# A change to a kernel

A Trainium2 kernel in Tile. Each change is traced through the code before it is run; then its result is given, and at the end why.

## The inputs

From the reference program:

~~~python
D_MODEL = 1024
BATCH = 1
SEQ = 512
DEPTH = 1
N_META = 16
CONV_WIDTH = D_MODEL
CONV_KERNEL = 31
RWKV_HEAD = 64
RWKV_HEADS = D_MODEL // RWKV_HEAD
RWKV_WIDTH = RWKV_HEADS * RWKV_HEAD
DECAY_LORA = 64
ICLR_LORA = 64
GATE_LORA = 160
D_FF = 2816
FFN_KERNEL = 3
ALPHA = (2.0 * DEPTH) ** 0.25
BETA = (8.0 * DEPTH) ** -0.25
LN_EPS = 1e-5
GN_EPS = 64e-5
N_RWKV_COLS = 3 * RWKV_WIDTH + DECAY_LORA + ICLR_LORA + GATE_LORA
N_IN = 2 * CONV_WIDTH + N_RWKV_COLS + 2 * D_MODEL
kernel_name = "hybrid_conformer_rwkv7_gated_deepnorm"
_first_inputs = setup_inputs
_narrow_inputs = setup_inputs
~~~

The reference program's inputs, by name, type and shape:

~~~text
x: float32 [1, 512, 1024]
meta_tokens: float32 [16, 1024]
ln_in_g: float32 [1024]
ln_in_b: float32 [1024]
w_in: float32 [1, 1024, 7456]
b_gate: float32 [1, 2048]
conv_dw: float32 [1, 31, 1024]
conv_dw_b: float32 [1, 1024]
conv_ln_g: float32 [1, 1024]
conv_ln_b: float32 [1, 1024]
w_conv_out: float32 [1, 1024, 1024]
rwkv_mu: float32 [1, 3360]
w0: float32 [1, 1024]
w_decay_up: float32 [1, 64, 1024]
a0: float32 [1, 1024]
a_up: float32 [1, 64, 1024]
g_up: float32 [1, 160, 1024]
k_k: float32 [1, 1024]
k_a: float32 [1, 1024]
r_k: float32 [1, 16, 64]
lnx_g: float32 [1, 1024]
lnx_b: float32 [1, 1024]
w_rwkv_out: float32 [1, 1024, 1024]
w_o: float32 [1, 1024, 1024]
ln1_g: float32 [1, 1024]
ln1_b: float32 [1, 1024]
ffn_up: float32 [1, 1024, 5632]
ffn_dw: float32 [1, 3, 5632]
ffn_down: float32 [1, 2816, 1024]
ln2_g: float32 [1, 1024]
ln2_b: float32 [1, 1024]
~~~

## The kernel

This version passes the check below. Parts that the changes do not touch are left out, as marked.

~~~python
from contextlib import ExitStack, nullcontext
from itertools import chain as chain_, cycle
import numpy as np
import concourse.bass as bass
import concourse.tile as tile
from concourse import mybir
from concourse.masks import make_identity
from concourse._compat import with_exitstack
F32 = mybir.dt.float32
F32R = mybir.dt.float32r
AF = mybir.ActivationFunctionType
ALU = mybir.AluOpType
PSUM = bass.MemoryType.PSUM
DRAM = bass.MemoryType.DRAM
P = 128
D = 1024
NK = D // P
SEQ = 512
NMETA = 16
T = SEQ + NMETA
HD = 64
NH = 16
NCH = 9
OFF = 64 - NMETA
DFF = 2816
NF = DFF // P
KC = 31
Q0 = 14
NQ = T - Q0
HALF = ((0, 272), (272, 528))
QH = ((14, 272), (272, 528))
C_RW = 2048
C_R, C_K, C_V = C_RW, C_RW + 1024, C_RW + 2048
C_LORA = C_RW + 3072
C_GA = C_LORA + 288
C_GB = C_GA + 1024
ALPHA = 2.0 ** 0.25
LN_EPS = 1e-5
GN_EPS = 64e-5
EXPM05 = float(np.exp(-0.5))
BACK = 3000
NKEEP = 6
GW = 132
SCHEDULE = ("G0 K0 P0 T0 G1 S01 K1 P1 C0 K2 F0 G2 S12 K3 P2 C1 G3 F1 K4 S23 G4 P3 C2 F2 A S34 K5 P4 C3 F3 G5 S4 A "
            "T5 K6 P5 G6 C4 F4 S56 P6 C5 K7 F5 G7 S67 A A A P7 C6 F6 S7 A A C7 A A N A A A A H A A A F7")
@with_exitstack
def hybrid_block(ctx: ExitStack, tc: tile.TileContext, a, out, dbg=None):
    nc = tc.nc
    V, S, G, TE = nc.vector, nc.scalar, nc.gpsimd, nc.tensor
    def dump(name, ap):
        if dbg is not None and name in dbg:
            nc.sync.dma_start(out=dbg[name], in_=ap)
    def pool(stack, name, side, **kw):
        return stack.enter_context(tc.tile_pool(name=name, bufs=1, side=side, reuse_waits="tile", **kw))
    front = tc.high_priority
    def back():
        return tc.high_priority(offset=-BACK)
    def behind(ins, first, why):
        tc.add_manual_dep(ins.ins, first.ins.name, mybir.DependencyInfo(mybir.DependencyClass.NoSync,
                                                                mybir.DependencyReason.DATA), reason=why)
    cp = pool(ctx, "const", "left")
    dr = ctx.enter_context(tc.tile_pool(name="scratch", bufs=1, space=DRAM))
# ... lines 63 to 66 left out
    def bank(tag, bufs):
        return psp.tile([P, 512], F32, name="ps_" + tag, tag=tag, bufs=bufs)
    gbank = lambda: bank("g", 3)
    xbank = lambda: bank("x", 2)
    abank = lambda: bank("a", 2)
    mbank = lambda: bank("m", 1)
    ident = cp.tile([P, P], F32, name="ident")
    make_identity(nc, ident)
    eps_ln = cp.tile([P, 1], F32, name="eps_ln")
    G.memset(eps_ln, LN_EPS)
    eps_gn = cp.tile([P, 1], F32, name="eps_gn")
    G.memset(eps_gn, GN_EPS)
    ones_d = cp.tile([P, P], F32, name="ones_d")
    G.memset(ones_d, 1.0 / D)
    bones = cp.tile([P, P], F32, name="bones")
# ... lines 82 to 84 left out
    e2 = cp.tile([P, 2], F32, name="e2")
# ... lines 86 to 88 left out
    cmask = cp.tile([P, P], F32, name="cmask")
# ... lines 90 to 95 left out
    smask = cp.tile([P, NCH, 65], F32, name="smask")
    G.memset(smask, 1.0)
    G.memset(smask[:, :, 0:1], 0.0)
    w0_init = cp.tile([32, 16], F32, name="w0_init")
    V.tensor_tensor(out=w0_init, in0=ident[0:32, 0:16], in1=ident[0:32, 16:32], op=ALU.add)
    prm = cp.tile([P, 128 + 27 + 31 * 8 + 3 * 44], F32, name="prm")
    names = ["w0", "a0", "k_k", "k_a", "r_k", "lnx_g", "lnx_b", "conv_dw_b",
             "conv_ln_g", "conv_ln_b", "ln1_g", "ln1_b"]
    col = {n: 43 + 8 * i for i, n in enumerate(names)}
    C_MU, C_BG, C_CW, C_FW = 16, 139, 155, 155 + 248
    hhi = hp.tile([P, NK, T], F32R, name="hhi")
    hlo = hp.tile([P, NK, T], F32R, name="hlo")
    def pcol(c, j=0, n=1):
        return prm[:, c + j:c + j + n]
    def par(name, j):
        return prm[:, col[name] + j:col[name] + j + 1]
    def split(dst_hi, dst_lo, src, hi_engine="s"):
        if hi_engine == "s":
            S.copy(out=dst_hi, in_=src)
        else:
            V.tensor_copy(out=dst_hi, in_=src)
        V.tensor_tensor(out=dst_lo, in0=src, in1=dst_hi.bitcast(F32), op=ALU.subtract)
    def wraw(raw_ap, shape, after=None):
        raw = wp.tile(shape, F32, name="wr", tag="wr", bufs=2)
        load = nc.sync.dma_start(out=raw, in_=raw_ap)
        if after is not None:
            behind(load, after, "weights behind the input")
        return raw
    def wparts(raw, shape, wpool, bufs=2):
        hi = wpool.tile(shape, F32R, name="wh", tag="wh", bufs=bufs)
        lo = wpool.tile(shape, F32R, name="wl", tag="wl", bufs=bufs)
        first = S.copy(out=hi, in_=raw)
        V.tensor_tensor(out=lo, in0=raw, in1=hi.bitcast(F32), op=ALU.subtract)
        return hi, lo, first
    def wsplit(raw_ap, shape, wpool, bufs=2):
        with front():
            return wparts(wraw(raw_ap, shape), shape, wpool or wp, bufs)[:2]
    def wcols(dram, c0):
        return dram[:, c0:c0 + P].rearrange("(k p) n -> p k n", p=P)
    def wload(dram, c0, wpool=None, bufs=2):
        return wsplit(wcols(dram, c0), [P, NK, P], wpool, bufs)
    hold = []
    def gemm(ps, w, xh, xl, sl, nk=NK):
        wh, wl = w
        for k in range(nk):
            first = TE.matmul(ps, wh[:, k, :], xh(k, sl), start=(k == 0), stop=False)
            if k == 0 and hold:
                behind(first, hold[-1], "work kept for the norm's waits")
            TE.matmul(ps, wl[:, k, :], xh(k, sl), start=False, stop=False)
            TE.matmul(ps, wh[:, k, :], xl(k, sl), start=False, stop=(k == nk - 1))
    def gemms(jobs, xh, xl, nk=NK):
        for k in range(nk):
            for ps, (wh, wl), sl in jobs:
                TE.matmul(ps, wh[:, k, :], xh(k, sl), start=(k == 0), stop=False)
                TE.matmul(ps, wl[:, k, :], xh(k, sl), start=False, stop=False)
                TE.matmul(ps, wh[:, k, :], xl(k, sl), start=False, stop=(k == nk - 1))
    turn, turn_a = cycle((gbank, xbank, gbank, xbank, gbank)), cycle((gbank, abank, gbank, abank, gbank))
    obank = lambda: next(turn)()
    cbank = lambda: next(turn_a)()
# ... lines 155 to 157 left out
    drv = cp.tile([P, 8 * 7 + 27 + 248 + 16 + 120], F32, name="drv")
    D_NKK, D_HKK, D_HKA, D_FKA, D_HW0, D_HA0 = (8 * i for i in range(6))
    D_OMU, D_HCW, D_HBG, D_SCW = 56, 83, 331, 347
    def dcol(c, j=0, n=1):
        return drv[:, c + j:c + j + n]
    def derive(dst, src, n, mul, add=0.0):
        V.tensor_scalar(out=drv[:, dst:dst + n], in0=prm[:, src:src + n], scalar1=mul, scalar2=add,
                        op0=ALU.mult, op1=ALU.add)
    ctx_a1, ctx_a2 = ExitStack(), ExitStack()
    sp = pool(ctx_a2, "scan", "left")
    c_dr = dr.tile([NK, P, NQ], F32, name="c_dr")
    o_dr = dr.tile([NK, P, NQ], F32, name="o_dr")
    g_dr = dr.tile([2 * NK, P, NQ], F32, name="g_dr")
    ya_dr = dr.tile([NK, P, NQ], F32, name="ya_dr")
    def shifted_half(dst, off, w, mi, hf, rows=P):
        t0, t1 = HALF[hf]
        if hf == 0:
            G.memset(dst[:, 0:off + 1], 0.0)
        pt = gbank()
        n = t1 - t0
        gemm(pt[:, :n], w, hh, hl, slice(t0, t1))
        m = n if t1 < T else n - 1
        with front():
            S.activation(out=dst[:rows, off + t0 + 1:off + t0 + 1 + m], in_=pt[:rows, :m], func=AF.Copy,
                         scale=prm[:rows, C_MU + mi:C_MU + mi + 1])
# ... lines 183 to 185 left out
    def shifted_gemm(dst, off, w, mi, rows=P):
        for hf in range(2):
            shifted_half(dst, off, w, mi, hf, rows)
    lwp = sp.tile([P, T], F32R, name="lwp")
    lap = sp.tile([P, T], F32R, name="lap")
    lg0h = sp.tile([P, T], F32R, name="lg0h")
    lg0l = sp.tile([P, T], F32R, name="lg0l")
    lg1p = sp.tile([96, T], F32R, name="lg1p")
    ctx_l = ExitStack()
    lp = pool(ctx_l, "lora", "right")
    lx = lp.tile([P, T], F32, name="lx")
    lg0 = lp.tile([P, T], F32, name="lg0")
    lg1 = lp.tile([32, T], F32, name="lg1")
    with tc.tile_pool(name="start", bufs=1, side="right", reuse_waits="tile") as st:
        prow = [st.tile([P, P], F32, name=f"prow{i}") for i in range(6)]
        xt = []
        def load_x(i):
            n = NMETA if i == 0 else P
            x_t = st.tile([P, D], F32, name=f"x_t{i}")
            src = a["meta_tokens"] if i == 0 else a["x"][0, (i - 1) * P:i * P, :]
            xt.append((x_t, n))
            return nc.sync.dma_start(out=x_t[:n], in_=src)
        with front():
            for i in range(3):
                xdma = load_x(i)
            vec = lambda n: (a[n] if len(a[n].shape) == 1 else a[n][0]).rearrange("(r p) -> r p", p=P)
            mu = a["rwkv_mu"][0]
            nc.scalar.dma_start(out=prow[0][0:8, :], in_=vec("ln_in_g"))
# ... lines 214 to 220 left out
        wr_.append(wraw(wcols(w_in, C_LORA + P), [P, NK, P], xdma))
        for i, n in enumerate(names):
            src = a[n][0].rearrange("(r q) n -> r (q n)", q=2) if n == "r_k" else vec(n)
            G.dma_start(out=prow[1][8 * i:8 * i + 8, :], in_=src)
        G.dma_start(out=prow[1][96:112, :], in_=vec("b_gate"))
# ... lines 226 to 230 left out
        G.dma_start(out=prow[5][0:44, :], in_=fw[88:132])
        def load_params(i, c0, n):
            pt = mbank()
            TE.transpose(pt[:, 0:n], prow[i][0:n, :], ident[0:n, 0:n])
            V.tensor_copy(out=prm[:, c0:c0 + n], in_=pt[:, 0:n])
        def norm(x_t, n):
            stt = st.tile([P, 2, 6], F32, name="stt", bufs=5)
            for i in range(2):
                V.bn_stats(out=stt[:n, i, :], in_=x_t[:n, 512 * i:512 * i + 512])
            mv = st.tile([P, 2], F32, name="mv", bufs=5)
            V.bn_aggr(out=mv[:n], in_=stt[:n])
            rs = st.tile([P, 1], F32, name="rs", bufs=5)
            root = S.activation(out=rs[:n], in_=mv[:n, 1:2], func=AF.Sqrt, bias=eps_ln[:n])
            V.reciprocal(out=rs[:n], in_=rs[:n])
            V.tensor_scalar(out=x_t[:n], in0=x_t[:n], scalar1=mv[:n, 0:1], scalar2=rs[:n],
                            op0=ALU.subtract, op1=ALU.mult)
            return root
        def to_channels(hf):
            t0, t1 = HALF[hf]
            for c in range(NK):
                pt = gbank()
                cols = 0
                for x_t, n in xt[0:3] if hf == 0 else xt[3:5]:
                    TE.transpose(pt[:, cols:cols + n], x_t[0:n, c * P:(c + 1) * P], ident[0:n, 0:n])
                    cols += n
                hf_t = st.tile([P, 272], F32, name="hf_t", bufs=3)
                S.activation(out=hf_t[:, :cols], in_=pt[:, :cols], func=AF.Identity,
                             scale=prm[:, c:c + 1], bias=prm[:, 8 + c:9 + c])
                split(hhi[:, c, t0:t1], hlo[:, c, t0:t1], hf_t[:, :cols], "s")
        with front():
            for x_t, n in xt[0:3]:
                root = norm(x_t, n)
# ... lines 263 to 278 left out
        shifted_gemm(lg1, 0, wload(w_in, C_LORA + 2 * P), 26, 32)
        c0 = 43
        for i, n in ((1, 112), (2, 128), (3, 120), (4, 88), (5, 44)):
            load_params(i, c0, n)
            c0 += n
        dump("hhi", hhi.bitcast(F32))
        dump("hlo", hlo.bitcast(F32))
# ... lines 286 to 309 left out
    wul = [sp.tile([P, 2, P], F32R, name=f"wul{i}") for i in range(2)]
# ... lines 311 to 313 left out
    def rkv(p):
        k = ra.tile([P, OFF + T], F32, name="k", bufs=2)
        v = ra.tile([P, 64 + OFF + T], F32, name="v", bufs=2)
        r = ra.tile([P, OFF + T], F32, name="r", bufs=2)
        for i, (dst, c, off) in enumerate(((k, C_K, OFF), (v, C_V, OFF + 64), (r, C_R, OFF))):
            shifted_gemm(dst, off, wload(w_in, c + P * p), p + (8, 16, 0)[i])
        return r, k, v
    def prep(p, r, k, v):
        wur = ra.tile([P, 2, P], F32, name="wur", bufs=1)
        for i, n in enumerate(("w_decay_up", "a_up")):
            for r0 in (0, 64):
                nc.sync.dma_start(out=wur[r0:r0 + 64, i, :], in_=a[n][0, :, P * p:P * p + P])
        wuh = ra.tile([P, 2, P], F32R, name="wuh", bufs=1)
        wl_p = wul[p % 2]
        S.copy(out=wuh, in_=wur)
        for i, rw in enumerate((slice(0, 64), slice(64, 128))):
            G.tensor_tensor(out=wl_p[rw, i, :], in0=wur[rw, i, :], in1=wuh[rw, i, :].bitcast(F32), op=ALU.subtract)
        E = ra.tile([P, NCH, 65], F32, name="E")
        cum = ra.tile([P, NCH, 65], F32, name="cum")
        Ei = ra.tile([P, NCH, 65], F32, name="Ei")
        th = ra.tile([P, OFF + T], F32, name="th")
        G.memset(E, 0.0)
        G.memset(th[:, 0:OFF], 0.0)
        for hf, (t0, t1) in enumerate(HALF):
            n = t1 - t0
            pt = abank()
            TE.matmul(pt[:, :n], wuh[:, 0, :], lwp[:, t0:t1], start=True, stop=False)
            TE.matmul(pt[:, :n], wl_p[:, 0, :], lwp[:, t0:t1], start=False, stop=True)
            if hf == 0:
                S.activation(out=E[:, 0, 65 - NMETA:65], in_=pt[:, 0:NMETA], func=AF.Tanh, scale=0.5,
                             bias=dcol(D_HW0, p))
                S.activation(out=E[:, 1:5, 1:65], in_=pt[:, NMETA:272].rearrange("p (c t) -> p c t", t=64),
                             func=AF.Tanh, scale=0.5, bias=dcol(D_HW0, p))
            else:
                S.activation(out=E[:, 5:9, 1:65], in_=pt[:, 0:256].rearrange("p (c t) -> p c t", t=64),
                             func=AF.Tanh, scale=0.5, bias=dcol(D_HW0, p))
            pt = abank()
            TE.matmul(pt[:, :n], wuh[:, 1, :], lap[:, t0:t1], start=True, stop=False)
            TE.matmul(pt[:, :n], wl_p[:, 1, :], lap[:, t0:t1], start=False, stop=True)
            S.activation(out=th[:, OFF + t0:OFF + t1], in_=pt[:, :n], func=AF.Tanh, scale=0.5,
                         bias=dcol(D_HA0, p))
        S.activation(out=E[:, :, 1:65], in_=E[:, :, 1:65], func=AF.Copy, scale=-0.5 * EXPM05, bias=-0.5 * EXPM05)
        V.tensor_tensor_scan(out=cum.rearrange("p c t -> p (c t)"), data0=smask.rearrange("p c t -> p (c t)"),
                             data1=E.rearrange("p c t -> p (c t)"), initial=0.0, op0=ALU.mult, op1=ALU.add)
        S.activation(out=E, in_=cum, func=AF.Exp)
        S.activation(out=Ei, in_=cum, func=AF.Exp, scale=-1.0)
        lc = sp.tile([P, NCH], F32, name="lc", bufs=2)
        V.tensor_copy(out=lc, in_=E[:, :, 64])
        AR = sp.tile([P, NCH, P], F32, name="AR", bufs=2)
        BK = ra.tile([P, NCH, P], F32, name="BK", bufs=1)
        c3 = lambda x: x.rearrange("p (c t) -> p c t", t=64)
        r3, k3, th3 = c3(r), c3(k), c3(th)
        V.scalar_tensor_tensor(out=AR[:, :, 0:64], in0=k3, scalar=dcol(D_NKK, p), in1=E[:, :, 0:64],
                               op0=ALU.mult, op1=ALU.mult)
        V.tensor_tensor(out=AR[:, :, 64:128], in0=r3, in1=E[:, :, 1:65], op=ALU.mult)
        V.scalar_tensor_tensor(out=BK[:, :, 0:64], in0=th3, scalar=1.0, in1=k3, op0=ALU.add, op1=ALU.mult)
        V.scalar_tensor_tensor(out=BK[:, :, 0:64], in0=BK[:, :, 0:64], scalar=dcol(D_HKK, p),
                               in1=Ei[:, :, 1:65], op0=ALU.mult, op1=ALU.mult)
        sq = ra.tile([P, 640], F32, name="sq", tag="tmp", bufs=2)[:, 0:OFF + T]
        S.activation(out=sq, in_=k, func=AF.Square, scale=par("k_k", p))
        S.activation(out=th, in_=th, func=AF.Identity, scale=dcol(D_HKA, p), bias=dcol(D_FKA, p))
        V.tensor_tensor(out=BK[:, :, 64:128], in0=k3, in1=th3, op=ALU.mult)
        rk = ra.tile([P, 640], F32, name="rk", tag="tmp", bufs=2)[:, 0:OFF + T]
        V.scalar_tensor_tensor(out=c3(rk), in0=r3, scalar=par("r_k", p), in1=BK[:, :, 64:128],
                               op0=ALU.mult, op1=ALU.mult)
        V.tensor_tensor(out=BK[:, :, 64:128], in0=BK[:, :, 64:128], in1=Ei[:, :, 1:65], op=ALU.mult)
        pm = mbank()
        toks = [(0, 66)] + [(64 + P * i, 64 + P * i + P) for i in range(4)]
        for i, (t0, t1) in enumerate(toks):
            TE.matmul(pm[0:t1 - t0, 2 * i:2 * i + 2], sq[:, t0:t1], e2, start=True, stop=True)
        nsc = ra.tile([P, 5, 2], F32, name="nsc", bufs=2)
        V.tensor_scalar(out=nsc[0:66, 0, :], in0=pm[0:66, 0:2], scalar1=1e-24, scalar2=None, op0=ALU.max)
        V.tensor_scalar(out=nsc[:, 1:5, :], in0=pm[:, 2:10].rearrange("p (c h) -> p c h", h=2),
                        scalar1=1e-24, scalar2=None, op0=ALU.max)
        V.reciprocal(out=nsc[0:66, 0, :], in_=nsc[0:66, 0, :])
        V.reciprocal(out=nsc[:, 1:5, :], in_=nsc[:, 1:5, :])
        nsb = ra.tile([P, 640], F32, name="nsb", tag="tmp", bufs=2).rearrange("p (c h n) -> p c h n", h=2, n=HD)
        S.copy(out=nsb[0:66, 0], in_=nsc[0:66, 0, :].unsqueeze(2).broadcast_to([66, 2, HD]))
        S.copy(out=nsb[:, 1:5], in_=nsc[:, 1:5, :].unsqueeze(3).broadcast_to([P, 4, 2, HD]))
        for g0, g1, c0, c1 in ((0, 3, 0, 5), (3, 5, 5, NCH)):
            pt = abank()
            for i in range(g0, g1):
                t0, t1 = toks[i]
                TE.transpose(pt[:, t0 - 64 * c0:t1 - 64 * c0], nsb[0:t1 - t0, i].rearrange("p h n -> p (h n)"),
                             ident[0:t1 - t0, 0:t1 - t0])
            V.tensor_tensor(out=BK[:, c0:c1, 0:64], in0=BK[:, c0:c1, 0:64],
                            in1=pt[:, 0:64 * (c1 - c0)].rearrange("p (c t) -> p c t", t=64), op=ALU.mult)
        bv = sp.tile([P, NQ], F32, name="bv", bufs=2)
        for t0, t1 in QH:
            pt = abank()
            n = t1 - t0
            TE.matmul(pt[:, :n], bones, rk[:, OFF + t0:OFF + t1], start=True, stop=True)
            V.tensor_tensor(out=bv[:, t0 - Q0:t1 - Q0], in0=pt[:, :n], in1=v[:, 64 + OFF + t0:64 + OFF + t1],
                            op=ALU.mult)
        Gt = sp.tile([P, 2, NCH, GW], F32, name="Gt", bufs=2)
        G.memset(Gt.rearrange("p h c (two x) -> p (h c two) x", two=2)[:, :, 64:66], 0.0)
        for c0, c1 in ((0, 1), (1, 5), (5, 9)):
            pts = [abank(), abank()]
            for c in range(c0, c1):
                for h in range(2):
                    o = pts[h][:, P * (c - c0):P * (c - c0 + 1)]
                    TE.matmul(o, BK[64 * h:64 * h + 64, c, :], AR[64 * h:64 * h + 64, c, :], start=True, stop=True)
            for h in range(2):
                V.tensor_tensor(out=Gt[:, h, c0:c1, :].rearrange("p c (two x) -> p c two x", two=2)[:, :, :, 0:64],
                                in0=pts[h][:, 0:P * (c1 - c0)].rearrange("p (c two t) -> p c two t", two=2, t=64),
                                in1=cmask.rearrange("p (two t) -> p two t", two=2).unsqueeze(1).broadcast_to(
                                    [P, c1 - c0, 2, 64]), op=ALU.mult)
        for c in range(1, NCH):
            S.activation(out=AR[:, c, :], in_=AR[:, c, :], func=AF.Copy, scale=lc[:, c - 1:c])
        BT = sp.tile([P, NCH, P], F32, name="BT", bufs=2)
        UV = sp.tile([P, NCH, P], F32, name="UV", bufs=2)
        G.memset(UV[0:64], 0.0)
        for c0, c1 in ((0, 1), (1, 5), (5, 9)):
            pt = abank()
            for c in range(c0, c1):
                TE.transpose(pt[:, P * (c - c0):P * (c - c0 + 1)], BK[:, c, :], ident)
            S.copy(out=BT[:, c0:c1, :], in_=pt[:, 0:P * (c1 - c0)].rearrange("p (c x) -> p c x", x=P))
            pt = abank()
            for c in range(c0, c1):
                TE.transpose(pt[:, P * (c - c0):P * (c - c0 + 1)], v[:, 64 * c:64 * c + P], ident)
            S.copy(out=UV[64:128, c0:c1, :], in_=pt[64:128, 0:P * (c1 - c0)].rearrange("p (c x) -> p c x", x=P))
        return dict(p=p, AR=AR, G=Gt, BT=BT, UV=UV, lc=lc, bv=bv)
    a21 = sp.tile([P, 4, P], F32, name="a21")
    t22 = sp.tile([P, 4, P], F32, name="t22")
    G.memset(a21, 0.0)
    G.memset(t22, 0.0)
    def solve(pr, extra=()):
        Gt = pr["G"]
        dA = dr.tile([2, 16, 32, 32], F32, name="dA", bufs=2)
        dB = dr.tile([16, 32, 32], F32, name="dB", bufs=2)
        dA0 = dr.tile([2, 16, 16], F32, name="dA0", bufs=2)
        dT = dr.tile([2, 16, 32, 32], F32, name="dT", bufs=2)
        dT0 = dr.tile([32, 16], F32, name="dT0", bufs=2)
        blk = [slice(0, 32), slice(32, 64)]
        for h in range(2):
            hc = slice(8 * h, 8 * h + 8)
            for b in range(2):
                nc.sync.dma_start(out=dA[b, hc].rearrange("c s t -> s c t"), in_=Gt[blk[b], h, 1:9, blk[b]])
            nc.scalar.dma_start(out=dB[hc].rearrange("c s t -> s c t"), in_=Gt[blk[0], h, 1:9, blk[1]])
        G.dma_start(out=dA0.rearrange("h s t -> s h t"), in_=Gt[OFF:64, :, 0, OFF:64])
        L = sp.tile([P, 32, 32], F32, name="L")
        W = sp.tile([P, 8, 32], F32, name="W")
        L0 = sp.tile([32, 16, 16], F32, name="L0")
        W0 = sp.tile([32, 16], F32, name="W0")
        a21s = sp.tile([P, 4, 32], F32, name="a21s", tag="s22", bufs=2)
        for q in range(4):
            nc.sync.dma_start(out=L[32 * q:32 * q + 32].rearrange("p s t -> p (s t)"),
                              in_=dA.rearrange("b c s t -> (b c) (s t)"))
        nc.scalar.dma_start(out=a21s, in_=dB.rearrange("(u i) s t -> (i s) u t", i=4))
        for h in range(2):
            G.dma_start(out=L0[16 * h:16 * h + 16].rearrange("p s t -> p (s t)"),
                        in_=dA0[h].rearrange("s t -> (s t)").unsqueeze(0).broadcast_to([16, 256]))
        for i in range(4):
            S.copy(out=a21[32 * i:32 * i + 32, :, 32 * i:32 * i + 32], in_=a21s[32 * i:32 * i + 32])
        G.memset(W, 0.0)
        w_flat = W.rearrange("p j t -> p (j t)")
        for q in range(4):
            G.memset(w_flat[32 * q:32 * q + 32, q:q + 36 * 7 + 1:36], 1.0)
        G.tensor_copy(out=W0, in_=w0_init)
        tmp = sp.tile([P, 96], F32, name="stmp")
        def step(s):
            nj, m = s // 4 + 1, 31 - s
            if nj == 1:
                yield V.scalar_tensor_tensor(out=W[:, 0, s + 1:32], in0=L[:, s, s + 1:32], scalar=W[:, 0, s:s + 1],
                                             in1=W[:, 0, s + 1:32], op0=ALU.mult, op1=ALU.add)
                return
            tv = tmp[:, 0:nj * m].rearrange("p (j t) -> p j t", t=m)
            yield V.tensor_tensor(out=tv, in0=L[:, s, s + 1:32].unsqueeze(1).broadcast_to([P, nj, m]),
                                  in1=W[:, 0:nj, s:s + 1].broadcast_to([P, nj, m]), op=ALU.mult)
            yield V.tensor_tensor(out=W[:, 0:nj, s + 1:32], in0=W[:, 0:nj, s + 1:32], in1=tv, op=ALU.add)
        def small():
            for s in range(15):
                yield V.scalar_tensor_tensor(out=W0[:, s + 1:16], in0=L0[:, s, s + 1:16], scalar=W0[:, s:s + 1],
                                             in1=W0[:, s + 1:16], op0=ALU.mult, op1=ALU.add)
        between, prev = chain_(small(), extra), None
        for s in range(31):
            for ins in step(s):
                if prev is not None:
                    behind(ins, prev, "work between dependent steps")
                prev = next(between, None)
        for _ in between:
            pass
        G.dma_start(out=dT0, in_=W0)
        for q in range(4):
            (nc.sync, nc.scalar)[q % 2].dma_start(out=dT.rearrange("b c j t -> (b c) j t")[:, q::4, :],
                                                  in_=W[32 * q:32 * q + 32])
        return dT, dT0
    def merge(pr, dT, dT0):
        Gt = pr["G"]
        blk = [slice(0, 32), slice(32, 64)]
        t11 = sp.tile([P, 4, 32], F32, name="t11")
        t22s = sp.tile([P, 4, 32], F32, name="t22s", tag="s22", bufs=2)
        nc.sync.dma_start(out=t11, in_=dT[0].rearrange("(u i) j t -> (i j) u t", i=4))
        nc.scalar.dma_start(out=t22s, in_=dT[1].rearrange("(u i) j t -> (i j) u t", i=4))
        for h in range(2):
            for b in range(2):
                nc.sync.dma_start(out=Gt[blk[b], h, 1:9, blk[b]],
                                  in_=dT[b, 8 * h:8 * h + 8].rearrange("c j t -> j c t"))
        G.dma_start(out=Gt[OFF:64, :, 0, OFF:64], in_=dT0.rearrange("(h j) t -> j h t", h=2))
        t11n = sp.tile([P, 4, 32], F32, name="t11n")
        V.transpose(out=t11n.rearrange("p u t -> p (u t)"), in_=t11.rearrange("p u t -> p (u t)"))
        for i in range(4):
            S.copy(out=t22[32 * i:32 * i + 32, :, 32 * i:32 * i + 32], in_=t22s[32 * i:32 * i + 32])
        pt = mbank()
        for u in range(4):
            TE.matmul(pt[:, 32 * u:32 * u + 32], a21[:, u, :], t11n[:, u, :], start=True, stop=True)
        pp = sp.tile([P, 4, 32], F32, name="pp")
        S.copy(out=pp, in_=pt[:, 0:P].rearrange("p (u t) -> p u t", t=32))
        pt = mbank()
        for u in range(4):
            TE.matmul(pt[0:32, P * u:P * u + P], pp[:, u, :], t22[:, u, :], start=True, stop=True)
        S.copy(out=Gt[0:32, :, 1:9, 32:64], in_=pt[0:32, :].rearrange("p (h c t) -> p h c t", h=2, t=32))
    Rz = [sp.tile([P, P], F32, name=f"Rz{i}") for i in range(2)]
    Sb = [sp.tile([P, P], F32, name=f"Sb{i}") for i in range(2)]
    for t_ in Rz + Sb:
        G.memset(t_, 0.0)
    def chain(pr):
        Y = sp.tile([P, 5, P], F32, name="Y", bufs=2)
        G.memset(Y[0:64, 0, :], 0.0)
        mm = lambda o, l, r, start: TE.matmul(o, l, r, start=start, stop=True, skip_group_check=True)
        Gt, UV, lc = pr["G"], pr["UV"], pr["lc"]
        half = [slice(0, 64), slice(64, 128)]
        at = lambda i, h: slice(P * i + 64 * h, P * i + 64 * h + 64)
        def keys(X, c, start):
            for h in range(2):
                mm(X[0:66, at(0, h)], Gt[:, h, c, 0:66], UV[:, c, half[h]], start and h == 0)
        X = xbank()
        keys(X, 0, True)
        for c in range(NCH):
            y0 = 0 if c % 2 == 1 else 64
            yo = Y[y0:y0 + 64, (c + 1) // 2, :]
            if c > 0:
                mm(X[:, 0:P], pr["AR"][:, c, :], Sb[(c - 1) % 2], False)
                keys(X, c, False)
            R = Rz[c % 2]
            S.copy(out=R[0:64, :], in_=X[0:64, 0:P])
            for h in range(2):
                mm(X[0:66, at(1, h)], Gt[:, h, c, 0:66], R[:, half[h]], False)
            S.copy(out=UV[0:64, c, :], in_=X[0:64, P:2 * P])
            if c < NCH - 1:
                Xn = xbank()
                mm(Xn[:, 2 * P:3 * P], pr["BT"][:, c, :], UV[:, c, :], True)
                for h in range(2):
                    o, n = Sb[c % 2][half[h], half[h]], Xn[half[h], at(2, h)]
                    if c == 0:
                        S.copy(out=o, in_=n)
                    else:
                        V.scalar_tensor_tensor(out=o, in0=Sb[(c - 1) % 2][half[h], half[h]],
                                               scalar=lc[half[h], c - 1:c], in1=n, op0=ALU.mult, op1=ALU.add)
            for h in range(2):
                mm(X[:, at(0, h)], Gt[:, h, c, 2:130], UV[:, c, half[h]], c == 0 and h == 0)
            S.copy(out=yo, in_=X[64:128, 0:P])
            X = Xn
        return Y
    def finish(pr, Y):
        p = pr["p"]
        ng = 5 * 2
        yv = Y.rearrange("p s (h n) -> p (s h) n", n=HD)
        bs = sp.tile([P, ng, 2, 3], F32, name="gbs", bufs=2)
        for i in range(ng):
            V.bn_stats(out=bs[:, i].rearrange("p a b -> p (a b)"), in_=yv[:, i, :])
        mv = sp.tile([P, 4, ng], F32, name="gmv", bufs=2)
        V.tensor_tensor(out=mv[:, 0], in0=bs[:, :, 0, 1], in1=bs[:, :, 1, 1], op=ALU.subtract)
        V.tensor_tensor(out=mv[:, 1], in0=bs[:, :, 0, 2], in1=bs[:, :, 1, 2], op=ALU.add)
        V.scalar_tensor_tensor(out=mv[:, 0], in0=mv[:, 0], scalar=HD / 4.0, in1=mv[:, 0], op0=ALU.mult, op1=ALU.mult)
        V.tensor_tensor(out=mv[:, 2], in0=bs[:, :, 0, 1], in1=bs[:, :, 1, 1], op=ALU.add)
        V.tensor_tensor(out=mv[:, 1], in0=mv[:, 1], in1=mv[:, 0], op=ALU.add)
        S.activation(out=mv[:, 1], in_=mv[:, 1], func=AF.Sqrt, scale=1.0 / HD, bias=eps_gn)
        V.reciprocal(out=mv[:, 1], in_=mv[:, 1])
        V.scalar_tensor_tensor(out=mv[:, 3], in0=mv[:, 2], scalar=-0.5, in1=mv[:, 1], op0=ALU.mult, op1=ALU.mult)
        for i in range(ng):
            S.activation(out=yv[:, i, :], in_=yv[:, i, :], func=AF.Identity, scale=mv[:, 1, i:i + 1],
                         bias=mv[:, 3, i:i + 1])
        pt = xbank()
        for s in range(1, 5):
            TE.transpose(pt[:, P * (s - 1):P * s], Y[:, s, :], ident)
        pm = xbank()
        TE.transpose(pm[:, 0:32], Y[96:128, 0, :], ident[96:128, 96:128])
        gur = sp.tile([P, 2, P], F32, name="gur", bufs=1)
        nc.sync.dma_start(out=gur[:, 0, :], in_=a["g_up"][0, 0:128, P * p:P * p + P])
        for r0 in (0, 32, 64):
            nc.sync.dma_start(out=gur[r0:r0 + 32, 1, :], in_=a["g_up"][0, 128:160, P * p:P * p + P])
        guh = sp.tile([P, 2, P], F32R, name="guh", bufs=1)
        gul = sp.tile([P, P], F32R, name="gul", bufs=1)
        S.copy(out=guh[:, 0, :], in_=gur[:, 0, :])
        S.copy(out=guh[0:96, 1, :], in_=gur[0:96, 1, :])
        G.tensor_tensor(out=gul, in0=gur[:, 0, :], in1=guh[:, 0, :].bitcast(F32), op=ALU.subtract)
        G.tensor_tensor(out=guh[32:64, 1, :], in0=gur[32:64, 1, :], in1=guh[32:64, 1, :].bitcast(F32),
                        op=ALU.subtract)
        on = sp.tile([P, NQ], F32, name="on", bufs=2)
        S.activation(out=on[:, 0:2], in_=pm[:, 30:32], func=AF.Identity, scale=par("lnx_g", p), bias=par("lnx_b", p))
        S.activation(out=on[:, 2:NQ], in_=pt, func=AF.Identity, scale=par("lnx_g", p), bias=par("lnx_b", p))
        V.tensor_tensor(out=on, in0=on, in1=pr["bv"], op=ALU.add)
        for t0, t1 in QH:
            pg = xbank()
            n = t1 - t0
            TE.matmul(pg[:, :n], guh[:, 0, :], lg0h[:, t0:t1], start=True, stop=False)
            TE.matmul(pg[:, :n], gul, lg0h[:, t0:t1], start=False, stop=False)
            TE.matmul(pg[:, :n], guh[:, 0, :], lg0l[:, t0:t1], start=False, stop=False)
            TE.matmul(pg[:, :n], guh[0:96, 1, :], lg1p[:, t0:t1], start=False, stop=True)
            V.tensor_tensor(out=on[:, t0 - Q0:t1 - Q0], in0=pg[:, :n], in1=on[:, t0 - Q0:t1 - Q0], op=ALU.mult)
        nc.sync.dma_start(out=o_dr[p], in_=on)
    pair = lambda x: x.rearrange("p (m two) -> p two m", two=2)
    def glu(j):
        w2 = wload(w_in, 1024 + P * j)
        w1 = wload(w_in, P * j)
        cpad = ra.tile([P, 2, (KC - 1 + T) // 2], F32, name="cpad", bufs=3)
        G.memset(cpad[:, :, 0:KC // 2], 0.0)
        col2 = lambda t: (KC - 1 + t) // 2
        for t0, t1 in HALF:
            n = t1 - t0
            pt = gbank()
            gemm(pt[:, :n], w2, hh, hl, slice(t0, t1))
            with front():
                S.activation(out=cpad[:, :, col2(t0):col2(t1)], in_=pair(pt[:, :n]), func=AF.Tanh, scale=0.5)
        for t0, t1 in HALF:
            n = t1 - t0
            pt = gbank()
            gemm(pt[:, :n], w1, hh, hl, slice(t0, t1))
            with front():
                c_ = cpad[:, :, col2(t0):col2(t1)]
                V.scalar_tensor_tensor(out=c_, in0=c_, scalar=1.0, in1=pair(pt[:, :n]), op0=ALU.add, op1=ALU.mult)
        return cpad
    def conv(j, cpad):
        m0, NM, HT = Q0 // 2, NQ // 2, KC // 2
        n0, n1 = NM + HT, NM + HT - 1
        d0 = ra.tile([P, n0], F32, name="cd0", bufs=1)
        d1 = ra.tile([P, n1], F32, name="cd1", bufs=1)
        x0, x1 = cpad[:, 0, m0:], cpad[:, 1, m0:]
        cs_ = ra.tile([P, NM], F32, name="csh", bufs=1)
        ev = ra.tile([P, 2, NM], F32, name="cev", bufs=1)
        acc = ra.tile([P, NQ], F32, name="cacc", bufs=1)
# ... lines 646 to 648 left out
        for i in range(1, HT + 1):
            yield V.scalar_tensor_tensor(out=cs_, in0=x1[:, i:i + NM],
                                         scalar=dcol(D_SCW, 8 * i + j) if i < HT else dcol(D_HCW, 8 * 2 * i + j),
                                         in1=cs_, op0=ALU.mult, op1=ALU.add)
        yp = pair(acc)
        for i in range(HT + 1):
            for b, d in ((0, d0), (1, d1)):
                if 2 * i + b < KC:
                    lasttap = 2 * i + b + 2 >= KC
                    yield V.scalar_tensor_tensor(out=yp[:, b, :] if lasttap else ev[:, b, :], in0=d[:, i:i + NM],
                                                 scalar=dcol(D_HCW, 8 * (2 * i + b) + j),
                                                 in1=cs_ if i == 0 else ev[:, b, :], op0=ALU.mult, op1=ALU.add)
        nc.sync.dma_start(out=c_dr[j], in_=acc)
    def gate(j):
        w = wload(w_in, C_GA + P * j)
        gt = sp.tile([P, NQ], F32, name="gt", bufs=2)
        for t0, t1 in QH:
            pt = gbank()
            n = t1 - t0
            gemm(pt[:, :n], w, hh, hl, slice(t0, t1))
            with front():
                S.activation(out=gt[:, t0 - Q0:t1 - Q0], in_=pt[:, :n], func=AF.Tanh, scale=0.5,
                             bias=dcol(D_HBG, j))
        nc.sync.dma_start(out=g_dr[j], in_=gt)
    qsl = [(slice(t0 - Q0, t1 - Q0), t1 - t0) for t0, t1 in QH]
    ctx_b1 = ExitStack()
    def conv_norm():
        rb = pool(ctx_b1, "conv", "right")
        zt = lambda dt, name: rb.tile([P, NQ], dt, name=name, tag="z", bufs=17)
        cs = []
        csum = rb.tile([P, NQ], F32, name="csum")
# ... lines 680 to 687 left out
        qsum = rb.tile([P, NQ], F32, name="qsum")
        rstd = rb.tile([P, NQ], F32, name="rstd")
        for sl, n in qsl:
            pm = abank()
            mean = TE.matmul(pm[:, :n], ones_d, csum[:, sl], start=True, stop=True)
            for j in range(NK):
                V.tensor_tensor(out=cs[j][:, sl], in0=cs[j][:, sl], in1=pm[:, :n], op=ALU.subtract)
        for j in range(NK):
            sq = qsum if j == 0 else zt(F32, "csq")
            S.activation(out=sq, in_=cs[j], func=AF.Square)
            if j > 0:
                V.tensor_tensor(out=qsum, in0=qsum, in1=sq, op=ALU.add)
        for sl, n in qsl:
            pm = abank()
            TE.matmul(pm[:, :n], ones_d, qsum[:, sl], start=True, stop=True)
            S.activation(out=rstd[:, sl], in_=pm[:, :n], func=AF.Sqrt, bias=eps_ln)
            V.reciprocal(out=rstd[:, sl], in_=rstd[:, sl])
# ... lines 705 to 714 left out
    for step in SCHEDULE.split():
# ... lines 716 to 720 left out
        elif what == "S":
            solved[p] = solve(prs[p], conv(q, cpads.pop(q)) if q >= 0 else ())
        elif what == "C":
            with front():
                merge(prs[p], *solved[p])
                ys[p] = chain(prs[p])
# ... lines 727 to 730 left out
        elif what == "T":
            with back():
                for _ in conv(p, cpads.pop(p)):
                    pass
# ... lines 735 to 742 left out
    for j in range(NK):
        ga = rb.tile([P, NQ], F32, name="ga", bufs=2)
        nc.sync.dma_start(out=ga, in_=g_dr[j])
        if j < 2:
            if j == 0:
                first = [wload(a["w_conv_out"][0], P * i) for i in range(2)]
                banks = [[cbank()[:, :n] for sl, n in qsl] for i in range(2)]
                gemms([(banks[i][x], first[i], qsl[x][0]) for i in range(2) for x in range(2)],
                      lambda k, s: zh[k][:, s], lambda k, s: zl[k][:, s])
        else:
            w = wload(a["w_conv_out"][0], P * j)
        for x, (sl, n) in enumerate(qsl):
            if j < 2:
                pt = banks[j][x]
            else:
                pt = cbank()
                gemm(pt[:, :n], w, lambda k, s: zh[k][:, s], lambda k, s: zl[k][:, s], sl)
            with front():
                V.scalar_tensor_tensor(out=ga[:, sl], in0=ga[:, sl], scalar=1.0, in1=pt[:, :n],
                                       op0=ALU.add, op1=ALU.mult)
# ... lines 763 to 768 left out
    ot = lambda dt, name: op.tile([P, NQ], dt, name=name, tag="ot", bufs=17)
    yt = lambda dt, name: mp.tile([P, NQ], dt, name=name, tag="yt", bufs=16)
# ... lines 771 to 779 left out
    for j in range(NK):
        gb_ = op.tile([P, NQ], F32, name="gb_", bufs=2)
        nc.sync.dma_start(out=gb_, in_=g_dr[8 + j])
        ya = op.tile([P, NQ], F32, name="ya", bufs=2)
        nc.sync.dma_start(out=ya, in_=ya_dr[j])
        if j < 2:
            if j == 0:
                first = [wload(a["w_rwkv_out"][0], P * i) for i in range(2)]
                banks = [[obank()[:, :n] for sl, n in qsl] for i in range(2)]
                gemms([(banks[i][x], first[i], qsl[x][0]) for i in range(2) for x in range(2)],
                      lambda k, s: oh[k][:, s], lambda k, s: ol[k][:, s])
        else:
            w = wload(a["w_rwkv_out"][0], P * j)
        yh.append(yt(F32R, "yh"))
        yl.append(yt(F32R, "yl"))
        for x, (sl, n) in enumerate(qsl):
            if j < 2:
                pt = banks[j][x]
            else:
                pt = obank()
                gemm(pt[:, :n], w, lambda k, s: oh[k][:, s], lambda k, s: ol[k][:, s], sl)
            with front():
                V.scalar_tensor_tensor(out=gb_[:, sl], in0=gb_[:, sl], scalar=1.0, in1=pt[:, :n],
                                       op0=ALU.add, op1=ALU.mult)
# ... lines 804 to 812 left out
    half_tile = lambda name, n, bufs: mp.tile([P, 258], F32, name=name, bufs=bufs)[:, :n]
    for (t0, t1), (sl, n) in zip(QH, qsl):
        pm, pv = abank(), abank()
        xs = []
        s1, s2 = half_tile("s1", n, 1), half_tile("s2", n, 1)
        for j in range(NK):
            w = kept[j] if j < NKEEP else wload(a["w_o"][0], P * j)
            pt = obank()
            x1 = half_tile("x1", n, 12)
            V.tensor_tensor(out=x1, in0=hhi[:, j, t0:t1].bitcast(F32), in1=hlo[:, j, t0:t1].bitcast(F32), op=ALU.add)
            gemm(pt[:, :n], w, lambda k, s: yh[k][:, s], lambda k, s: yl[k][:, s], sl)
            with front():
                V.scalar_tensor_tensor(out=x1, in0=x1, scalar=ALPHA, in1=pt[:, :n], op0=ALU.mult, op1=ALU.add)
            xs.append(x1)
            if j > 0:
                V.tensor_tensor(out=s1, in0=xs[0] if j == 1 else s1, in1=x1, op=ALU.add)
        TE.matmul(pm[:, :n], ones_d, s1, start=True, stop=True)
        with front():
            for j in range(NK):
                V.tensor_tensor(out=xs[j], in0=xs[j], in1=pm[:, :n], op=ALU.subtract)
                sq = s2 if j == 0 else half_tile("xsq", n, 2)
                S.activation(out=sq, in_=xs[j], func=AF.Square)
                if j > 0:
                    V.tensor_tensor(out=s2, in0=s2, in1=sq, op=ALU.add)
            TE.matmul(pv[:, :n], ones_d, s2, start=True, stop=True)
            rs1 = mp.tile([P, 258], F32, name="rs1")[:, :n]
            S.activation(out=rs1, in_=pv[:, :n], func=AF.Sqrt, bias=eps_ln)
# ... lines 840 to 848 left out
    hidh = fp.tile([P, NF, SEQ], F32R, name="hidh")
    hidl = fp.tile([P, NF, SEQ], F32R, name="hidl")
    res = fp.tile([P, 4, D], F32, name="res")
    ctx_u = ExitStack()
    up = pool(ctx_u, "up", "right")
    def up_block(js):
        us = {}
        ws = [(j, i) for j in js for i in range(2)]
        wt = {x: wload(a["ffn_up"][0], DFF * x[1] + P * x[0], fw if x[1] else wp) for x in ws}
        pu = {x: up.tile([P, NQ], F32, name="pu", bufs=4) for x in ws}
        for i_, (sl, n) in enumerate(qsl):
            pts = [obank() for x in ws]
            jobs = [(pt[:, :n], wt[x], sl) for pt, x in zip(pts, ws)]
            for some in [jobs] if i_ else [[job] for job in jobs]:
                gemms(some, lambda k, s: h1h[:, k, s], lambda k, s: h1l[:, k, s])
            for pt, x in zip(pts, ws):
                with front():
                    S.copy(out=pu[x][:, sl], in_=pt[:, :n])
        for j, i in ws:
            m = NF * i + j
            u = up.tile([P, SEQ], F32, name="u", bufs=3)
# ... lines 870 to 880 left out
    for j in range(2, NF):
        c = j - 2
        if c < NK:
            h1 = up.tile([P, SEQ], F32, name="h1", bufs=2)
            V.tensor_tensor(out=h1, in0=h1h[:, c, 2:NQ].bitcast(F32), in1=h1l[:, c, 2:NQ].bitcast(F32), op=ALU.add)
        up_block([j])
        if c < NK:
            pt = abank()
            for t in range(4):
                TE.transpose(pt[:, P * t:P * t + P], h1[:, P * t:P * t + P], ident)
# ... lines 891 to 895 left out
    g2 = dn.tile([P, D], F32, name="g2")
    b2 = dn.tile([P, D], F32, name="b2")
    nc.scalar.dma_start(out=g2, in_=a["ln2_g"][0].partition_broadcast(P))
    nc.scalar.dma_start(out=b2, in_=a["ln2_b"][0].partition_broadcast(P))
    acc = [[psf.tile([P, 512], F32, name="psf", tag="f", bufs=8) for _ in range(2)] for _ in range(4)]
    wd = [wsplit(a["ffn_down"][0, P * k:P * k + P, :], [P, D], fw if k % 2 else wp) for k in range(NF)]
    def down(k, t, d):
        ts = slice(P * t, P * t + P)
        ds = slice(512 * d, 512 * d + 512)
        TE.matmul(acc[t][d], hidh[:, k, ts], wd[k][0][:, ds], start=(k == 0), stop=False)
        TE.matmul(acc[t][d], hidl[:, k, ts], wd[k][0][:, ds], start=False, stop=False)
        TE.matmul(acc[t][d], hidh[:, k, ts], wd[k][1][:, ds], start=False, stop=(k == NF - 1))
    for k in range(NF - 4):
        for t in range(4):
            for d in range(2):
                down(k, t, d)
    for t in range(4):
        x2 = dn.tile([P, D], F32, name="x2", bufs=2)
        st2 = dn.tile([P, 2, 6], F32, name="st2", bufs=2)
# ... lines 915 to 921 left out
        mv2 = dn.tile([P, 2], F32, name="mv2", bufs=2)
        V.bn_aggr(out=mv2, in_=st2)
        rs2 = dn.tile([P, 1], F32, name="rs2", bufs=2)
# ... lines 925 to 937 left out
_INS = ["x", "meta_tokens", "ln_in_g", "ln_in_b", "w_in", "b_gate", "conv_dw", "conv_dw_b", "conv_ln_g",
        "conv_ln_b", "w_conv_out", "rwkv_mu", "w0", "w_decay_up", "a0", "a_up", "g_up", "k_k", "k_a", "r_k",
        "lnx_g", "lnx_b", "w_rwkv_out", "w_o", "ln1_g", "ln1_b", "ffn_up", "ffn_dw", "ffn_down", "ln2_g", "ln2_b"]
def kernel(**inputs):
    import concourse.bacc as bacc
    from concourse.bass_utils import run_bass_kernel_spmd
    nc = bacc.Bacc("TRN2", target_bir_lowering=False, num_devices=1)
    arrays, aps = {}, {}
    for name in _INS:
        v = np.ascontiguousarray(inputs[name])
        arrays[f"in_{name}_dram"] = v
        aps[name] = nc.dram_tensor(f"in_{name}_dram", v.shape, mybir.dt.from_np(v.dtype), kind="ExternalInput").ap()
    out = nc.dram_tensor("out_0_dram", (1, SEQ, D), F32, kind="ExternalOutput").ap()
    with tile.TileContext(nc) as tc:
        hybrid_block(tc, aps, out)
    r = run_bass_kernel_spmd(nc, [arrays], core_ids=[0])
    return r.results[0]["out_0_dram"]
~~~

## The check

Each version is built for the chip and then run in the instruction-level simulator with its race detector on. The run must end, and the outputs must be finite and agree with the reference within bounds. A version can fail by a data race, a semaphore race, a deadlock, NaN or inf, wrong values, a read of memory that it has not written, or a refusal by the build. The simulator fills memory that was never written with NaN and refuses most reads of bytes that still belong to an earlier tile. Tile gives a tile its slot at its first write; tiles of one tag take their slots in the order in which the code first writes them, while other ready work may be reordered; a deadlock over slots is found when the kernel is built. The race detector takes semaphore waits and drains, with what follows from them, as order. Queue order serves between TensorE's matmuls and transposes, except in the row-tile case below; on another engine it does not order a compute instruction's write after an earlier compute instruction's read, whatever the distance. It also counts as data races, when nothing orders them, two engines on one PSUM bank and 32-partition quadrant, reads included; two matmuls from different row tiles of one tiling mode into one bank and quadrant; and two Pool instructions in which different Q7 cores both read or both write the same 16 partitions, the cores being counted from each operand's start partition. A wait on an engine's compute instruction covers its earlier compute instructions. Most reads of SBUF or PSUM bytes last written under another tensor's name are refused, padding included.

## Change 1, to the kernel above

~~~diff
--- before.py
+++ after.py
@@ -407,13 +407,21 @@
                             op=ALU.mult)
         Gt = sp.tile([P, 2, NCH, GW], F32, name="Gt", bufs=2)
         G.memset(Gt.rearrange("p h c (two x) -> p (h c two) x", two=2)[:, :, 64:66], 0.0)
-        for c0, c1 in ((0, 1), (1, 5), (5, 9)):
-            pts = [abank(), abank()]
-            for c in range(c0, c1):
-                for h in range(2):
-                    o = pts[h][:, P * (c - c0):P * (c - c0 + 1)]
-                    TE.matmul(o, BK[64 * h:64 * h + 64, c, :], AR[64 * h:64 * h + 64, c, :], start=True, stop=True)
-            for h in range(2):
+        parts = ((0, 1), (1, 5), (5, 9))
+        score_banks = {}
+        for i, (c0, c1) in enumerate(parts):
+            pts = score_banks[i] = [gbank(), mbank()] if i == 0 else [abank(), abank()]
+            with front():
+                for c in range(c0, c1):
+                    for h in range(2):
+                        o = pts[h][:, P * (c - c0):P * (c - c0 + 1)]
+                        TE.matmul(o, BK[64 * h:64 * h + 64, c, :], AR[64 * h:64 * h + 64, c, :], start=True,
+                                  stop=True)
+            if i == 0:
+                continue
+            for i_, h in ((0, 0), (0, 1), (1, 0), (1, 1)) if i == 1 else ((2, 0), (2, 1)):
+                c0, c1 = parts[i_]
+                pts = score_banks[i_]
                 V.tensor_tensor(out=Gt[:, h, c0:c1, :].rearrange("p c (two x) -> p c two x", two=2)[:, :, :, 0:64],
                                 in0=pts[h][:, 0:P * (c1 - c0)].rearrange("p (c two t) -> p c two t", two=2, t=64),
                                 in1=cmask.rearrange("p (two t) -> p two t", two=2).unsqueeze(1).broadcast_to(
@@ -544,7 +552,6 @@
             yo = Y[y0:y0 + 64, (c + 1) // 2, :]
             if c > 0:
                 mm(X[:, 0:P], pr["AR"][:, c, :], Sb[(c - 1) % 2], False)
-                keys(X, c, False)
             R = Rz[c % 2]
             S.copy(out=R[0:64, :], in_=X[0:64, 0:P])
             for h in range(2):
@@ -563,6 +570,8 @@
             for h in range(2):
                 mm(X[:, at(0, h)], Gt[:, h, c, 2:130], UV[:, c, half[h]], c == 0 and h == 0)
             S.copy(out=yo, in_=X[64:128, 0:P])
+            if c < NCH - 1:
+                keys(Xn, c + 1, False)
             X = Xn
         return Y
     def finish(pr, Y):
~~~

### Trace

1. The diff, hunk by hunk.
- Hunk 1 (`prep`): part 0 of the score matmuls takes `[gbank(), mbank()]` (PSUM tags g with 3 slots, m with 1) instead of two tag-a banks. All score matmuls go under `front()`. The masked evacuation of part 0 into `Gt` moves behind part 1's matmuls. New names: `parts`, `score_banks`, `i_`.
- Hunk 2 (`chain`): `keys(X, c, False)` leaves its place after `mm(X[:, 0:P], AR, Sb, False)`.
- Hunk 3 (`chain`): `keys(Xn, c + 1, False)` is added at the end of trips c = 0..7. It writes `Xn[0:66, 0:128]` (tag x, 2 slots) and reads `Gt[:, h, c+1, 0:66]` and `UV[:, c+1, :]`.

2. Hunk 1, the loop by hand.
- i = 0: matmuls for c = 0 into the g bank (h = 0) and the m bank (h = 1), columns 0:128; then `continue`.
- i = 1: c = 1..4 into two a banks, columns 0:512; then evacuations (0,0), (0,1), (1,0), (1,1), with `c0, c1 = parts[i_]` and `pts = score_banks[i_]`.
- i = 2: the `for` header rebinds `c0, c1` to (5, 9) and `pts` to fresh a banks; evacuations (2,0), (2,1).
All six (part, head) blocks of `Gt` are written once, with matching ranges. Each VectorE instruction still has one PSUM input.

3. Do the two row tiles meet in one bank? h = 0 reads `BK[0:64]`, h = 1 reads `BK[64:128]`, and they write `pts[0]` and `pts[1]`. These are two tiles live together until their evacuations, so they hold different banks. The reused a slots of part 2 are written only after VectorE has read part 1. A bank newly handed to these matmuls was released after its earlier readers finished, and those waited on the earlier matmuls.

4. Can the new m and g tiles deadlock? Tag m has one slot. In `prep` the previous m tile is `pm`, read by the two `tensor_scalar` lines into `nsc`, which come before and need nothing from the scores. The score tile in m is released by evacuation (0,1), which needs only the part 0 matmul, `cmask` and the `Gt` slot. The next m tile belongs to a later `prep` or `merge`. The g tile follows the `gemm` banks of earlier G, K and A steps, whose evacuations precede it in the code. Part 1's a banks wait on the `bv` loop's banks, released by VectorE lines earlier in the code. Every wait points backwards in code order. The schedule dispatch is partly left out and the hunk does not alter it. PSUM stays at 3 + 2 + 2 + 1 = 8 banks.

5. Hunks 2 and 3, the order of writes to one bank. For the bank that serves chunk c + 1, allocated as `Xn` in trip c:
- `mm(Xn[:, 2 * P:3 * P], BT, UV, True)`: start, all 128 partitions, columns 256:384.
- new: `keys(Xn, c + 1, False)`: partitions 0:66, columns 0:64 and 64:128.
- trip c + 1: `mm(X[:, 0:P], AR[:, c+1, :], Sb[c % 2], False)`: 128 partitions, columns 0:128.
Before the change the last two were in the opposite order. The `AR` matmul found every bit in columns 0:128 clear and overwrote all 128 partitions, and `keys` then added on 0:66.

6. What does the `AR` matmul find now? The Trainium skill, "PSUM — Partial Sum Buffer", states that a start matmul clears the written-bits of the whole bank on the quadrants it writes and leaves the data. It also states that any matmul write sets the bits per 32-partition quadrant and column, so that inactive partitions of a written quadrant get the bit while keeping old data, and a later matmul without start adds onto that old data. After the start all four quadrants are clear. `keys` has M = 66, which touches quadrants 0, 1, 2. So for columns 0:128:
- partitions 0:66: written by `keys`, and `AR·Sb` adds: the same sum as before.
- partitions 66:96: bit set, data untouched, and `AR·Sb` adds onto stale contents.
- partitions 96:128: bit clear, overwritten properly.

7. Are partitions 66:96 used? `mm(X[:, at(0, h)], Gt[:, h, c, 2:130], UV[:, c, half[h]], ...)` adds onto them, since its start flag is false for c > 0. Then `S.copy(out=yo, in_=X[64:128, 0:P])` carries them to `Y`. Rows 2..31 of each chunk's 64 output rows, for c = 1..8, take the stale term. Rows 64 and 65 receive zeros from `keys` through the memset of `Gt` columns 64:66, and are sound.

8. What lies in those bytes? In pair 0 the printed lines before C0 show no `xbank()` outside `chain`, and F0 comes later.
- Bank for c = 0: `keys(X, 0, True)` starts on 0:66. The last `mm` starts again with h = 0 on 128 partitions and h = 1 overwrites, so columns 0:128 are fully written.
- Bank for c = 1 is the second x slot. Before trip 1 only columns 256:384 and partitions 0:66 of columns 0:128 were written. Partitions 66:96 of columns 0:128 were never written by a printed line.
- Bank for c = 2 reuses the first slot: 66:96 holds chunk 0's output under the earlier tile. For c = 8 it holds chunk 6's.
The simulator follows the written-bits and fills unwritten memory with NaN. At c = 1 of pair 0 the sum on 66:96 is NaN plus a product. Lines between the start pool and `rkv` are left out and are not relied on.

9. Which symptom comes first? The accumulation target is the matmul's output, not a read operand. By the time `S.copy` reads `X[64:128, 0:P]`, the `AR` matmul of this tile has written those bytes under this tile's name, so a refused read is not the expected form. NaN enters `Y` at partitions 2..31 of slot 1, and passes through `bn_stats`, `on`, `o_dr[0]` and the output projections. The state path `R`, `UV[0:64]`, `Sb` does not read partitions 66:96 of columns 0:128 and stays finite.

10. The inputs and ordering of the moved `keys`. `UV[0:64, c+1]` is still zero from `G.memset(UV[0:64], 0.0)` until trip c + 1 copies into it. `Gt` was completed by `merge`. The readers of `Xn[half[h], at(2, h)]` on ScalarE or VectorE share the bank with the new write; Tile serialises two engines on one bank of a tile, as it did for the `AR` matmul there before. Both matmuls use 128 rows, so no row tiles differ.

11. Weighing. Hunk 1 closes on indices, banks and slots. The swapped order in `chain` leaves stale data under set bits on partitions 66:96 on every schedule. The first instance falls on never-written bytes of the second x slot, so NaN is expected to reach the output. A refusal of the accumulation as a read of unwritten memory is a lesser reading.

Verdict before the run: it produces NaN or inf (chance of passing: 7 in 100).

### Result

The version read memory that it had not written, or went out of bounds.

~~~text
RuntimeError: Attempt to read data for psum tensor ps_x_1749 (id: 94) accessed memory that's partially uninitialized
~~~

## Trying a fix

Steps 6 to 8 found it: `ps_x_1749` is an `xbank()` tile, 1749 and id 94 being its labels. Partitions 66:96, marked by `keys` with M = 66 but left unfilled, are most likely what the `AR` matmul's accumulation reads. Early `keys` must stay within quadrants 0 and 1.

~~~diff
--- before.py
+++ after.py
@@ -544,6 +544,7 @@
         at = lambda i, h: slice(P * i + 64 * h, P * i + 64 * h + 64)
         def keys(X, c, start):
+            n = 66 if start else 64
             for h in range(2):
-                mm(X[0:66, at(0, h)], Gt[:, h, c, 0:66], UV[:, c, half[h]], start and h == 0)
+                mm(X[0:n, at(0, h)], Gt[:, h, c, 0:n], UV[:, c, half[h]], start and h == 0)
         X = xbank()
         keys(X, 0, True)
~~~

With M = 64, quadrants 2 and 3 stay clear after the `BT` start, so the `AR` matmul overwrites 64:128 and adds to `keys` on 0:64. The dropped rows 64 and 65 carried zeros. Chunk 0 keeps 66, because its start must clear quadrant 2 for the 66-row `R` matmul. All operands still span 128 rows. The remaining risk is a fault in the moved score banks that the first message hid; their slots and readers look sound. Chance of passing: 90 in 100.

The patched version passed the check.

The run confirms that narrowing the early `keys` to 64 rows stops the refused read with both moves of the change kept; the patched version was not run on a chip. The patch cures the fault, adds no wait and gives up no overlap, only zero rows 64 and 65. "Must stay within quadrants 0 and 1" is too strong: issuing `keys` behind the `AR` matmul would serve too. Keeping 66 rows at c = 0 was not tested apart.

## Why change 1 failed

The Trainium skill, "PSUM — Partial Sum Buffer", decides it: written-bits are set per quadrant and column, and a matmul without start adds where one is set. Before the change the 128-row `AR` matmul came first and overwrote.

A chip would be harmed (not run). The page says it raises no error. The bank for c = 3 would add chunk 1's leftovers, which `X[64:128, 0:P]` copies into `Y`.

The trace in hindsight. Failure and cause were forecast correctly; the symptom was not. Step 6 decided it.

Step 9 is false in "a refused read is not the expected form" and "NaN enters `Y`": the run stopped on a refused read. Its premise, "not a read operand", was a guess about the simulator. Step 8's "the sum on 66:96 is NaN plus a product" falls with it if, as is likely, the accumulation itself was refused. Step 11 is false in "NaN is expected to reach the output"; the refusal it ranked as a lesser reading occurred.

Steps 4 and 8 rested on the partly left-out schedule dispatch. The patched version keeps the `prep` change, which settles steps 2 and 3 for the simulator only, and step 4 at the build. It also keeps the early `keys`, which bears out step 10 there. The message does not name the trip.

To carry over. When matmuls into one PSUM region are reordered, check whether the one now first ends inside a 32-partition quadrant while a later one without start covers more partitions of that quadrant. On the columns they share, unless a start in between clears the bits, the later one then accumulates onto whatever those partitions held before, never written or stale.
